# Reordering the start of the forward retention phase: second-tile transpose, its hi/lo split, and the decay tables around the first tile

A Trainium2 kernel in raw Bass, reviewed for correctness before it was run.

## The reference

~~~python
import jax, jax.numpy as jnp
from jax import lax
import numpy as np
D_MODEL = 1024
BATCH = 1
SEQ = 2048
DEPTH = 1
DEC_BATCH = 1
DEC_SEQ = 512
PAST_LEN = 128
MIX_WIDTH = D_MODEL
RET_WIDTH = MIX_WIDTH // 2
RET_HEADS = 4
RET_DK = RET_WIDTH // RET_HEADS
RET_DV = RET_WIDTH // RET_HEADS
RET_CHUNK = 128
MLA_HEADS = 8
MLA_D_NOPE = 64
MLA_D_ROPE = 32
MLA_D_V = (MIX_WIDTH - RET_WIDTH) // MLA_HEADS
MLA_Q_LORA = D_MODEL // 4
MLA_KV_LORA = D_MODEL // 8
MLA_BLOCK_Q = 128
N_EXPERTS = 16
EXPERT_FF = D_MODEL
EC_CAPACITY_FACTOR = 2
ROPE_BASE = 10000.0
LN_EPS = 1e-5
RMS_EPS = 1e-6
DN_ALPHA = (2.0 * DEPTH) ** 0.25
DN_BETA = (8.0 * DEPTH) ** -0.25
IN_COLS = 4 * RET_WIDTH + MLA_Q_LORA + MLA_KV_LORA + MLA_D_ROPE
kernel_name = "hymba_retnet_mla_ec_moe_encoder"
def layer_norm(x, w, b):
    xf = x.astype(jnp.float32)
    mu = jnp.mean(xf, axis=-1, keepdims=True)
    var = jnp.mean(jnp.square(xf - mu), axis=-1, keepdims=True)
    return ((xf - mu) * lax.rsqrt(var + LN_EPS) * w.astype(jnp.float32) + b.astype(jnp.float32)).astype(x.dtype)
def rms_norm(x, w):
    xf = x.astype(jnp.float32)
    ms = jnp.mean(jnp.square(xf), axis=-1, keepdims=True)
    return (xf * lax.rsqrt(ms + RMS_EPS) * w.astype(jnp.float32)).astype(x.dtype)
def rope(x):
    S, d = x.shape[1], x.shape[-1]
    inv = 1.0 / (ROPE_BASE ** (jnp.arange(0, d, 2, dtype=jnp.float32) / d))
    ang = jnp.arange(S, dtype=jnp.float32)[:, None] * inv[None, :]
    shape = (S,) + (1,) * (x.ndim - 3) + (d // 2,)
    cos = jnp.cos(ang).reshape(shape)
    sin = jnp.sin(ang).reshape(shape)
    xf = x.astype(jnp.float32)
    x1, x2 = xf[..., : d // 2], xf[..., d // 2:]
    return jnp.concatenate([x1 * cos - x2 * sin, x2 * cos + x1 * sin], axis=-1).astype(x.dtype)
def retention_one_direction(q, k, v, log_gamma, strict):
    B, H, S, dk = q.shape
    dv = v.shape[-1]
    C = RET_CHUNK
    n = S // C
    qc = q.reshape(B, H, n, C, dk)
    kc = k.reshape(B, H, n, C, dk)
    vc = v.reshape(B, H, n, C, dv)
    pos = jnp.arange(C, dtype=jnp.float32)
    diff = pos[:, None] - pos[None, :]
    mask = (diff > 0) if strict else (diff >= 0)
    decay = jnp.where(mask[None], jnp.exp(log_gamma[:, None, None] * jnp.maximum(diff, 0.0)[None]), 0.0)
    scores = jnp.einsum('bhncd,bhnmd->bhncm', qc, kc) * decay[None, :, None]
    o_intra = jnp.einsum('bhncm,bhnme->bhnce', scores, vc)
    k_w = jnp.exp(log_gamma[:, None] * (C - 1 - pos)[None, :])
    kv = jnp.einsum('bhncd,bhnce->nbhde', kc * k_w[None, :, None, :, None], vc)
    chunk_decay = jnp.exp(log_gamma * C)[None, :, None, None]
    def step(state, kv_c):
        return chunk_decay * state + kv_c, state
    _, prev = lax.scan(step, jnp.zeros((B, H, dk, dv), q.dtype), kv)
    q_w = jnp.exp(log_gamma[:, None] * (pos + 1.0)[None, :])
    o_cross = jnp.einsum('bhncd,nbhde->bhnce', qc * q_w[None, :, None, :, None], prev)
    return (o_intra + o_cross).reshape(B, H, S, dv)
def bidirectional_retention(q, k, v, log_gamma_fwd, log_gamma_bwd):
    fwd = retention_one_direction(q, k, v, log_gamma_fwd, False)
    flip = lambda t: jnp.flip(t, axis=2)
    bwd = flip(retention_one_direction(flip(q), flip(k), flip(v), log_gamma_bwd, True))
    return fwd + bwd
def mla_attention(q_nope, q_rope, k_nope, k_rope, v):
    B, S, H, _ = q_nope.shape
    nb = S // MLA_BLOCK_Q
    scale = (MLA_D_NOPE + MLA_D_ROPE) ** -0.5
    def to_blocks(t):
        return jnp.moveaxis(t.reshape((B, nb, MLA_BLOCK_Q) + t.shape[2:]), 1, 0)
    def block(args):
        qn, qr = args
        s = (jnp.einsum('bqhd,bkhd->bhqk', qn, k_nope)
             + jnp.einsum('bqhd,bkd->bhqk', qr, k_rope)).astype(jnp.float32) * scale
        p = jax.nn.softmax(s, axis=-1).astype(v.dtype)
        return jnp.einsum('bhqk,bkhd->bqhd', p, v)
    out = lax.map(block, (to_blocks(q_nope), to_blocks(q_rope)))
    return jnp.moveaxis(out, 0, 1).reshape(B, S, H * MLA_D_V)
def token_mixer(x, w_in, ret_decay_fwd, ret_decay_bwd, ret_gn_w, mla_q_norm_w, mla_w_uq,
                mla_kv_norm_w, mla_w_ukv, mla_out_norm_w, w_out):
    B, S, _ = x.shape
    proj = x @ w_in
    sizes = [RET_WIDTH, RET_WIDTH, RET_WIDTH, RET_WIDTH, MLA_Q_LORA, MLA_KV_LORA, MLA_D_ROPE]
    offsets = np.cumsum(sizes)[:-1].tolist()
    rq, rk, rv, rg, cq, ckv, kr = jnp.split(proj, offsets, axis=-1)
    rq = rope(rq.reshape(B, S, RET_HEADS, RET_DK))
    rk = rope(rk.reshape(B, S, RET_HEADS, RET_DK)) * (RET_DK ** -0.5)
    rv = rv.reshape(B, S, RET_HEADS, RET_DV)
    to_bhsd = lambda t: jnp.transpose(t, (0, 2, 1, 3)).astype(jnp.float32)
    o = bidirectional_retention(to_bhsd(rq), to_bhsd(rk), to_bhsd(rv),
                                jax.nn.log_sigmoid(ret_decay_fwd.astype(jnp.float32)),
                                jax.nn.log_sigmoid(ret_decay_bwd.astype(jnp.float32)))
    o = jnp.transpose(o, (0, 2, 1, 3))
    mu = jnp.mean(o, axis=-1, keepdims=True)
    var = jnp.mean(jnp.square(o - mu), axis=-1, keepdims=True)
    o = ((o - mu) * lax.rsqrt(var + LN_EPS)).reshape(B, S, RET_WIDTH) * ret_gn_w.astype(jnp.float32)
    ret_out = jax.nn.silu(rg) * o.astype(x.dtype)
    q = (rms_norm(cq, mla_q_norm_w) @ mla_w_uq).reshape(B, S, MLA_HEADS, MLA_D_NOPE + MLA_D_ROPE)
    q_nope, q_rope = q[..., :MLA_D_NOPE], rope(q[..., MLA_D_NOPE:])
    kv = (rms_norm(ckv, mla_kv_norm_w) @ mla_w_ukv).reshape(B, S, MLA_HEADS, MLA_D_NOPE + MLA_D_V)
    k_nope, v = kv[..., :MLA_D_NOPE], kv[..., MLA_D_NOPE:]
    k_rope = rope(kr)
    mla_out = rms_norm(mla_attention(q_nope, q_rope, k_nope, k_rope, v), mla_out_norm_w)
    return jnp.concatenate([ret_out, mla_out], axis=-1) @ w_out
def expert_choice_moe(x2d, w_router, w_gate, w_up, w_down):
    n, D = x2d.shape
    cap = EC_CAPACITY_FACTOR * n // N_EXPERTS
    affinity = jax.nn.softmax((x2d @ w_router).astype(jnp.float32), axis=-1)
    gates, idx = lax.top_k(affinity.T, cap)
    xe = x2d[idx]
    h = jax.nn.silu(jnp.einsum('ecd,edf->ecf', xe, w_gate)) * jnp.einsum('ecd,edf->ecf', xe, w_up)
    ye = jnp.einsum('ecf,efd->ecd', h, w_down) * gates[..., None].astype(x2d.dtype)
    return jnp.zeros_like(x2d).at[idx.reshape(-1)].add(ye.reshape(-1, D))
def encoder_layer(x, w_in, ret_decay_fwd, ret_decay_bwd, ret_gn_w, mla_q_norm_w, mla_w_uq,
                  mla_kv_norm_w, mla_w_ukv, mla_out_norm_w, w_out, ln1_w, ln1_b,
                  w_router, w_gate, w_up, w_down, ln2_w, ln2_b):
    mix = token_mixer(x, w_in, ret_decay_fwd, ret_decay_bwd, ret_gn_w, mla_q_norm_w, mla_w_uq,
                      mla_kv_norm_w, mla_w_ukv, mla_out_norm_w, w_out)
    x = layer_norm(DN_ALPHA * x + mix, ln1_w, ln1_b)
    B, S, D = x.shape
    moe = expert_choice_moe(x.reshape(B * S, D), w_router, w_gate, w_up, w_down).reshape(B, S, D)
    return layer_norm(DN_ALPHA * x + moe, ln2_w, ln2_b)
def setup_inputs(seed: int = 0) -> dict:
    key = jax.random.key(seed)
    ks = jax.random.split(key, 24)
    f32 = jnp.float32
    nrm = lambda k, shape, scale: jax.random.normal(k, shape, f32) * scale
    decay_base = jnp.asarray(np.log(2.0 ** (5 + np.arange(RET_HEADS)) - 1.0), f32)
    return {
        "x_prompt": nrm(ks[0], (BATCH, SEQ, D_MODEL), 1.0),
        "x_sample": nrm(ks[1], (DEC_BATCH, DEC_SEQ, D_MODEL), 1.0),
        "w_in": nrm(ks[2], (DEPTH, D_MODEL, IN_COLS), D_MODEL ** -0.5),
        "ret_decay_fwd": decay_base[None] + nrm(ks[3], (DEPTH, RET_HEADS), 0.1),
        "ret_decay_bwd": decay_base[None] + nrm(ks[4], (DEPTH, RET_HEADS), 0.1),
        "ret_gn_w": 1.0 + nrm(ks[5], (DEPTH, RET_WIDTH), 0.01),
        "mla_q_norm_w": 1.0 + nrm(ks[6], (DEPTH, MLA_Q_LORA), 0.01),
        "mla_w_uq": nrm(ks[7], (DEPTH, MLA_Q_LORA, MLA_HEADS * (MLA_D_NOPE + MLA_D_ROPE)), MLA_Q_LORA ** -0.5),
        "mla_kv_norm_w": 1.0 + nrm(ks[8], (DEPTH, MLA_KV_LORA), 0.01),
        "mla_w_ukv": nrm(ks[9], (DEPTH, MLA_KV_LORA, MLA_HEADS * (MLA_D_NOPE + MLA_D_V)), MLA_KV_LORA ** -0.5),
        "mla_out_norm_w": 1.0 + nrm(ks[10], (DEPTH, MLA_HEADS * MLA_D_V), 0.01),
        "w_out": nrm(ks[11], (DEPTH, MIX_WIDTH, D_MODEL), MIX_WIDTH ** -0.5 * DN_BETA),
        "ln1_w": 1.0 + nrm(ks[12], (DEPTH, D_MODEL), 0.01),
        "ln1_b": nrm(ks[13], (DEPTH, D_MODEL), 0.01),
        "w_router": nrm(ks[14], (DEPTH, D_MODEL, N_EXPERTS), D_MODEL ** -0.5),
        "w_gate": nrm(ks[15], (DEPTH, N_EXPERTS, D_MODEL, EXPERT_FF), D_MODEL ** -0.5),
        "w_up": nrm(ks[16], (DEPTH, N_EXPERTS, D_MODEL, EXPERT_FF), D_MODEL ** -0.5),
        "w_down": nrm(ks[17], (DEPTH, N_EXPERTS, EXPERT_FF, D_MODEL), EXPERT_FF ** -0.5 * DN_BETA),
        "ln2_w": 1.0 + nrm(ks[18], (DEPTH, D_MODEL), 0.01),
        "ln2_b": nrm(ks[19], (DEPTH, D_MODEL), 0.01),
    }
def reference(x_prompt, x_sample, w_in, ret_decay_fwd, ret_decay_bwd, ret_gn_w, mla_q_norm_w, mla_w_uq,
              mla_kv_norm_w, mla_w_ukv, mla_out_norm_w, w_out, ln1_w, ln1_b, w_router, w_gate, w_up,
              w_down, ln2_w, ln2_b):
    y_prompt = x_prompt
    y_sample = x_sample
    for l in range(DEPTH):
        layer_params = (w_in[l], ret_decay_fwd[l], ret_decay_bwd[l], ret_gn_w[l], mla_q_norm_w[l], mla_w_uq[l],
                        mla_kv_norm_w[l], mla_w_ukv[l], mla_out_norm_w[l], w_out[l], ln1_w[l], ln1_b[l],
                        w_router[l], w_gate[l], w_up[l], w_down[l], ln2_w[l], ln2_b[l])
        y_prompt = encoder_layer(y_prompt, *layer_params)
        y_sample = encoder_layer(y_sample, *layer_params)
    return (y_prompt, y_sample)
_drawn_inputs = setup_inputs
def setup_inputs(seed=0):
    import zlib
    import numpy as np
    out = dict(_drawn_inputs(seed))
    spreads = {}
    factors = {'ret_gn_w': 8.0,
     'mla_q_norm_w': 8.0,
     'mla_kv_norm_w': 7.296,
     'mla_out_norm_w': 8.0,
     'ln1_w': 4.835,
     'ln1_b': 5.082,
     'ln2_w': 5.783,
     'ln2_b': 5.681}
    for name, (base, spread) in spreads.items():
        noise = np.random.default_rng([zlib.crc32(name.encode()), seed]).standard_normal(out[name].shape)
        drawn = base * np.exp(spread * noise) if base else spread * noise
        out[name] = __import__('jax').numpy.asarray(drawn.astype(out[name].dtype))
    for name, factor in factors.items():
        out[name] = (out[name] * factor).astype(out[name].dtype)
    return out
~~~

## The kernel before

This version passed the check below.

Parts that the change does not touch are left out, as marked.

~~~python
from contextlib import ExitStack
import concourse.bass as bass
from concourse import mybir
F32 = mybir.dt.float32
F32R = mybir.dt.float32r
BF16 = mybir.dt.bfloat16
F16 = mybir.dt.float16
I32 = mybir.dt.int32
ALU = mybir.AluOpType
ACT = mybir.ActivationFunctionType
AX = mybir.AxisListType.X
P = 128
D = 1024
DK = D // P
SEQ_P, SEQ_S = 2048, 512
T = SEQ_P + SEQ_S
NT = T // P
NTP = SEQ_P // P
RH, RD = 4, 128
RW = RH * RD
QL, KVL, KR = 256, 128, 32
LAT = QL + KVL + KR
MH, MN, MV = 8, 64, 64
E, FF = 16, 1024
CAP_P, CAP_S = 2 * SEQ_P // E, 2 * SEQ_S // E
ALPHA = 2.0 ** 0.25
LN_EPS, RMS_EPS = 1e-5, 1e-6
RSCALE = float(RD) ** -0.5
MSCALE = float(MN + KR) ** -0.5
C_ID, C_TRI, C_D1, C_D2 = 0, 128, 256, 384
C_POS = 512
C_KEEP = C_POS + 4
C_IOTA = C_KEEP + 2 * NT
C_TOK = C_IOTA + CAP_P
C_W = C_TOK + 2 * NT
def wait_from_one(eng, sem, n):
    if isinstance(n, int) and n <= 0:
        return
    eng.wait_ge(sem, n)
def wait_apart(eng, sem, n, passed):
    eng.wait_ge(sem, n).then_inc(passed, 1)
def mm3(pe, out, a, b, first, last):
    pe.matmul(out, a[0], b[0], start=first, stop=False)
    pe.matmul(out, a[0], b[1], start=False, stop=False)
    return pe.matmul(out, a[1], b[0], start=False, stop=last)
# ... lines 46 to 53 left out
class Core:
# ... lines 55 to 58 left out
    def sem(self, name):
        self.counted.append(self.nc.alloc_semaphore(name))
# ... lines 61 to 65 left out
def setup_phase(c, ctx):
    nc = c.nc
    gap = lambda n, width: ctx.enter_context(nc.sbuf_tensor(n, [P, width], F32))
    gap("gap_const", 32)
    c.const = ctx.enter_context(nc.sbuf_tensor("const", [P, C_W], F32))
    gap("gap_shared", 40)
    c.ident = c.const[:, C_ID:C_ID + P]
    c.shared = ctx.enter_context(nc.sbuf_tensor("shared", [P, 9 * D + DK], F32))
    c.psum = ctx.enter_context(nc.psum_tensor("psum", [P, 8, 512], F32))
    c.decayT = ctx.enter_context(nc.sbuf_tensor("decayT", [P, RH, P], F32))
    c.kw = ctx.enter_context(nc.sbuf_tensor("kw", [P, RH, 2], F32))
    c.qw = ctx.enter_context(nc.sbuf_tensor("qw", [P, 2, RH], F32))
    c.cd = ctx.enter_context(nc.sbuf_tensor("cd", [P, 2, RH], F32))
    c.lg = ctx.enter_context(nc.sbuf_tensor("lg", [P, 2, RH], F32))
# ... lines 80 to 99 left out
def early_weights(c):
    W = RW + LAT
    return [c.shared[:, at:at + W] for at in (2 * W, 2 * W + 3 * RW, 2 * W + 6 * RW, 0, W)]
def retention_forward_phase(c):
    nc, d = c.nc, c.d
    W = 3 * RW
    d["xT"] = nc.dram_tensor("xT", (NT, P, 2, D), F32, kind="Internal").ap()
    with ExitStack() as ph:
        sb = lambda n, s, dt=F32: ph.enter_context(nc.sbuf_tensor(n, s, dt))
        w_hi, w_lo = sb("wa_hi", [P, DK, W], F32R), sb("wa_lo", [P, DK, W], F32R)
        load_w, w_make_hi, w_make_lo, w_ready = split_weights(c, ph, "wa", d["w_in"][:, 0:W], w_hi, w_lo, W, 4)
        decays, de, dz, dzz, dacc, dtmp = (sb(n, [P, 2 * RH]) for n in ("dx", "de", "dz", "dzz", "dacc", "dtmp"))
        arg, arg2 = sb("arg", [P, RH, P]), sb("arg2", [P, 6, RH])
        sb("gap_xaT", [P, 56])
        const_in, ln_steps, exps, tables = (c.sem(n) for n in ("const_in", "ln_steps", "exp_steps", "tables"))
        LN_STEPS, ARG_STEPS = 2 + 5 + 20 + 3, 2 * RH + 5
        x = [c.shared[:, (6 + b) * D:(7 + b) * D] for b in range(2)]
# ... lines 117 to 140 left out
        B_Q, B_K, B_V = 2, 3, 4
# ... lines 142 to 151 left out
        def edge(t):
            if isinstance(t, int):
                return t >= 1, t < NT, t + 1 < NT
            return True, True, True
        with nc.Block() as block:
            @block.sync
            def _(sp):
# ... lines 159 to 167 left out
                def slot(t, b):
                    before, now, after = edge(t)
                    if isinstance(t, int) and t == NT - 2:
                        sp.wait_ge(w_ready, DK)
                        for k, dst in enumerate(early_weights(c)):
                            sp.dma_start(dst, d["w_in"][k * P:(k + 1) * P, W:W + RW + LAT]).then_inc(early_in, 16)
                    if not isinstance(t, int) or 0 < t < NT - 1:
                        sp.wait_ge(s["x_turned"], t)
                        sp.wait_ge(s["k_rotated"], t)
                        sp.dma_start(x[1 - b][:], rows[t + 1]).then_inc(x_in[1 - b], 16)
                        sp.dma_start(rt[1 - b][:].rearrange("p a n -> p (a n)"), rope_rows[t + 1]
                                     ).then_inc(x_in[1 - b], 16)
                    if now:
                        sp.wait_ge(s["x_lo_made"], t + 1)
                        sp.dma_start(d["xT"][t], xT[b][:].rearrange("p a k n -> p a (k n)").bitcast(F32)
# ... lines 183 to 195 left out
            def _(pe):
                def turn(t, b, arrived):
                    pe.wait_ge(x_in[b], arrived)
                    wait_from_one(pe, s["x_hi_made"], t)
# ... lines 200 to 211 left out
                def slot(t, b):
                    if isinstance(t, int) and t == 0:
                        project_first()
                        return
                    before, now, after = edge(t)
                    o = 1 - b
                    if now:
                        pe.wait_ge(s["x_hi_made"], t + 1)
                        pe.wait_ge(s["x_lo_made"], t + 1)
                        project(t, b, 0, B_Q, s["q_projected"], s["q_rotated"])
                    if before:
                        pe.wait_ge(s["q_rotated"], t)
                        pe.wait_ge(s["k_rotated"], t)
                        if not isinstance(t, int) or t >= 2:
                            pe.wait_ge(s["o_made"], t - 1)
                        for h in range(RH):
# ... lines 228 to 230 left out
                        ins.then_inc(s["qk_turned"], 1)
                    if now:
                        project(t, b, 1, B_K, s["k_projected"], s["k_rotated"])
                    if before:
# ... lines 235 to 245 left out
                        ins.then_inc(s["kv_made"], 1)
                    if after:
                        turn(t + 1, o, t * 16 + (32 if b == 0 else 48))
                    if now:
                        project(t, b, 2, B_V, s["v_projected"], s["v_copied"])
                    if before:
                        pe.wait_ge(s["masked"], t)
                        for h in range(RH):
                            ins = pe.matmul(ps[:, 7, h * P:(h + 1) * P], probs[:, h, :], v_[o][:, h, :],
                                            start=True, stop=True)
                        ins.then_inc(s["mixed"], 1)
                        pe.wait_ge(s["state_made"], t)
                        pe.wait_ge(s["kvb_copied"], t)
                        for h in range(RH):
                            ins = pe.matmul(ps[:, 5, h * P:(h + 1) * P], rec[o][:, 0, h, :], state[o][:, h, :],
                                            start=True, stop=True)
                        ins.then_inc(s["crossed"], 1)
                def project_first():
                    pe.wait_ge(s["x_hi_made"], 1)
                    pe.wait_ge(s["x_lo_made"], 1)
                    for k in range(DK):
                        pe.wait_ge(w_ready, k + 1)
                        for g, done in enumerate((s["q_projected"], s["k_projected"], s["v_projected"])):
                            cols = slice(g * RW, (g + 1) * RW)
                            ins = mm3(pe, ps[:, B_Q + g, :], (x_hi[0][:, k, :], x_lo[0][:, k, :]),
                                      (w_hi[:, k, cols], w_lo[:, k, cols]), k == 0, k == DK - 1)
                            if k == DK - 1:
                                ins.then_inc(done, 1)
                    turn(1, 1, 32)
                pe.wait_ge(s["state_zeroed"], 1)
                pe.wait_ge(const_in, 48)
                turn(0, 0, 32)
                per_tile(pe, slot)
            @block.scalar
            def _(a):
                a.wait_ge(ln_steps, 2)
                a.activation(de[:], dtmp[:], ACT.Exp).then_inc(exps, 1)
                def take_x_hi(t, b):
                    a.wait_ge(s["x_turned"], t + 1)
                    a.activation(x_hi[b].rearrange("p k n -> p (k n)"),
                                 ps[:, 0:2, :].rearrange("p a n -> p (a n)"), ACT.Copy).then_inc(s["x_hi_made"], 1)
                def slot(t, b):
                    before, now, after = edge(t)
                    o = 1 - b
                    if before:
                        a.wait_ge(s["qk_turned"], t)
                        if not isinstance(t, int) or t >= 3:
                            a.wait_ge(rec_out[o], t * 8 - (16 if b == 0 else 8))
                        a.activation(rec[o][:, 0, :, :], ps[:, 5, :].rearrange("p (h e) -> p h e", h=RH), ACT.Copy
                                     ).then_inc(s["qT_copied"], 1)
                        a.activation(flat(kT[:]), ps[:, 6, :], ACT.Copy).then_inc(s["kT_copied"], 1)
                        a.wait_ge(s["kv_made"], t)
                        a.activation(flat(rec[o][:, 1, :, :]), ps[:, 6, :], ACT.Copy).then_inc(s["kvb_copied"], 1)
                    if after:
                        if not isinstance(t, int) or t >= 1:
                            a.wait_ge(xT_out[o], t * 8 + (0 if b == 0 else 8))
                        take_x_hi(t + 1, o)
                    if now:
                        a.wait_ge(s["v_projected"], t + 1)
                        a.activation(flat(v_[b][:]), ps[:, B_V, :], ACT.Copy).then_inc(s["v_copied"], 1)
                take_x_hi(0, 0)
                w_make_hi(a)
                a.wait_ge(ln_steps, LN_STEPS + ARG_STEPS)
                a.activation(arg[:], arg[:], ACT.Exp).then_inc(exps, 1)
                a.activation(arg2[:], arg2[:], ACT.Exp).then_inc(exps, 1)
                a.wait_ge(exps, 3)
                a.activation(c.decayT[:], arg[:], ACT.Copy, scale=RSCALE).then_inc(tables, 1)
                a.activation(c.kw[:].rearrange("p h a -> p a h"), arg2[:, 0:2, :], ACT.Copy, scale=RSCALE).then_inc(tables, 1)
                a.activation(c.qw[:], arg2[:, 2:4, :], ACT.Copy).then_inc(tables, 1)
                a.activation(c.cd[:], arg2[:, 4:6, :], ACT.Copy).then_inc(tables, 1)
                per_tile(a, slot)
            @block.vector
            def _(v):
                for b in range(2):
                    ins = v.memset(state[b][:], 0.0)
                ins.then_inc(s["state_zeroed"], 1)
                steps = [0]
                def step(ins):
                    steps[0] += 1
                    ins.then_inc(ln_steps, 1)
                    v.wait_ge(ln_steps, steps[0])
                def make_logs():
                    v.wait_ge(const_in, 48)
                    step(v.tensor_scalar(dtmp[:], decays[:], -1.0, None, ALU.mult))
                    step(v.tensor_tensor(dtmp[:], dtmp[:], decays[:], ALU.min))
                    v.wait_ge(exps, 1)
                    step(v.tensor_scalar(dtmp[:], de[:], 2.0, None, ALU.add))
                    step(v.reciprocal(dacc[:], dtmp[:]))
                    step(v.tensor_tensor(dz[:], de[:], dacc[:], ALU.mult))
                    step(v.tensor_tensor(dzz[:], dz[:], dz[:], ALU.mult))
                    step(v.memset(dacc[:], 1.0 / 21))
                    for k in range(19, 0, -2):
                        step(v.tensor_tensor(dtmp[:], dacc[:], dzz[:], ALU.mult))
                        step(v.tensor_scalar(dacc[:], dtmp[:], 1.0 / k, None, ALU.add))
                    step(v.tensor_tensor(dtmp[:], dacc[:], dz[:], ALU.mult))
                    step(v.tensor_scalar(dz[:], decays[:], 0.0, None, ALU.min))
                    lgf = c.lg[:].rearrange("p a h -> p (a h)")
                    step(v.scalar_tensor_tensor(out=lgf, in0=dtmp[:], scalar=-2.0, in1=dz[:], op0=ALU.mult, op1=ALU.add))
                def make_exponents():
                    pos = lambda j: c.const[:, C_POS + j:C_POS + j + 1]
                    for h in range(RH):
                        step(v.tensor_scalar(arg[:, h, :], c.const[:, C_D1:C_D1 + P], c.lg[:, 0, h:h + 1], None, ALU.mult))
                        step(v.scalar_tensor_tensor(out=arg[:, h, :], in0=c.const[:, C_D2:C_D2 + P],
                                                    scalar=c.lg[:, 1, h:h + 1], in1=arg[:, h, :],
                                                    op0=ALU.mult, op1=ALU.add))
                    for j in range(4):
                        step(v.tensor_scalar(arg2[:, j, :], c.lg[:, j % 2, :], pos(j), None, ALU.mult))
                    step(v.tensor_scalar(arg2[:, 4:6, :], c.lg[:], float(P), None, ALU.mult))
                def take_x_lo(t, b):
                    v.wait_ge(s["x_hi_made"], t + 1)
                    v.tensor_tensor(x_lo[b].rearrange("p k n -> p (k n)"),
                                    ps[:, 0:2, :].rearrange("p a n -> p (a n)"),
                                    x_hi[b].rearrange("p k n -> p (k n)").bitcast(F32), ALU.subtract
                                    ).then_inc(s["x_lo_made"], 1)
                def rotate(t, b, bank, out, projected, turning, rotated, last_rotated, last):
                    v.wait_ge(projected, t + 1)
                    wait_from_one(v, last_rotated, last)
                    src = ps[:, bank, :].rearrange("p (h e) -> p h e", h=RH)
                    v.tensor_tensor(rot[:], src, bc(rt[b][:, 0, :], 1, [P, RH, RD]), ALU.mult)
                    half = RD // 2
                    for j in range(2):
                        ins = v.tensor_tensor(rot2[:, :, j * half:(j + 1) * half],
                                              src[:, :, (1 - j) * half:(2 - j) * half],
                                              bc(rt[b][:, 1, j * half:(j + 1) * half], 1, [P, RH, half]), ALU.mult)
                    ins.then_inc(turning, 1)
                    v.wait_ge(turning, t + 1)
                    v.tensor_tensor(out[:], rot[:], rot2[:], ALU.add).then_inc(rotated, 1)
                def slot(t, b):
                    before, now, after = edge(t)
                    o = 1 - b
                    if now:
                        rotate(t, b, B_Q, q[b], s["q_projected"], s["q_turning"], s["q_rotated"], s["k_rotated"], t)
                        rotate(t, b, B_K, k_[b], s["k_projected"], s["k_turning"], s["k_rotated"], s["q_rotated"], t + 1)
                    if before:
                        v.wait_ge(s["scored"], t)
                        v.tensor_tensor(flat(probs[:]), ps[:, 7, :], flat(c.decayT[:]), ALU.mult
                                        ).then_inc(s["masked"], 1)
                        keep = c.const[:, bass.ds(t + (C_KEEP - 1), 1)]
                        v.scalar_tensor_tensor(out=decayed[:], in0=state[o][:], scalar=keep,
                                               in1=bc(c.cd[:, 0, :], 2, [P, RH, RD]), op0=ALU.mult, op1=ALU.mult
                                               ).then_inc(s["state_decayed"], 1)
                        v.wait_ge(s["kv_made"], t)
                        v.wait_ge(s["state_decayed"], t)
                        v.scalar_tensor_tensor(out=flat(state[b][:]), in0=ps[:, 5, :], scalar=keep,
                                               in1=flat(decayed[:]), op0=ALU.mult, op1=ALU.add
                                               ).then_inc(s["state_made"], 1)
                    if after:
                        take_x_lo(t + 1, o)
                    if now:
                        if isinstance(t, int) and t == 0:
                            v.wait_ge(tables, 4)
                        v.wait_ge(s["v_copied"], t + 1)
                        for f in range(2):
                            ins = v.tensor_tensor(vw[b][:, :, f, :], v_[b][:], bc(c.kw[:, :, f], 2, [P, RH, RD]),
                                                  ALU.mult)
                        ins.then_inc(s["v_weighted"], 1)
                    if before:
                        v.wait_ge(s["crossed"], t)
                        v.tensor_tensor(weighted[:], ps[:, 5, :].rearrange("p (h e) -> p h e", h=RH),
                                        bc(c.qw[:, 0, :], 2, [P, RH, RD]), ALU.mult).then_inc(s["cross_weighted"], 1)
                        v.wait_ge(s["cross_weighted"], t)
                        if not isinstance(t, int) or t >= 3:
                            v.wait_ge(rec_out[o], t * 8 - (16 if b == 0 else 8))
                        v.tensor_tensor(rec[o][:, 2, :, :], ps[:, 7, :].rearrange("p (h e) -> p h e", h=RH),
                                        weighted[:], ALU.add).then_inc(s["o_made"], 1)
                make_logs()
                take_x_lo(0, 0)
                w_make_lo(v)
                make_exponents()
                per_tile(v, slot)
def retention_backward_phase(c, latents):
    nc, d = c.nc, c.d
    W0, W = 3 * RW, RW + LAT
    cq_hi, cq_lo, ckv_hi, ckv_lo, krT = latents
    c.w_then_q = ExitStack()
    big = c.big = c.w_then_q.enter_context(nc.sbuf_tensor("w_then_q", [P, DK * W], F32R))
    PREP0, NRAW = 5, 14
    LAST = NT + 5
    PREP_BANK = (6, 7, 0, 1)
    d["kn"] = nc.dram_tensor("kn", (2, MH * MN, T), F32, kind="Internal").ap()
    d["kr"] = nc.dram_tensor("kr", (2, KR, T), F32, kind="Internal").ap()
    d["qn"] = nc.dram_tensor("qn", (2, MH * MN, T), F32, kind="Internal").ap()
    d["qr"] = nc.dram_tensor("qr", (2, MH * KR, T), F32, kind="Internal").ap()
    d["v"] = nc.dram_tensor("v", (2, NT, P, MH * MV), F32, kind="Internal").ap()
    with ExitStack() as ph:
        sb = lambda n, s, dt=F32: ph.enter_context(nc.sbuf_tensor(n, s, dt))
        taken = [0]
        def shared(n):
            taken[0] += n
            return c.shared[:, taken[0] - n:taken[0]]
        w_hi, w_lo = big[:].rearrange("p (k n) -> p k n", k=DK), sb("wb_lo", [P, DK, W], F32R)
        uq_hi, uq_lo = sb("uq_hi", [P, 2, D], F32R), sb("uq_lo", [P, 2, D], F32R)
        raw_more = [shared(W)[:, 0:W] for b in range(2)] + [sb("wb_stage2", [P, W + 32])[:, 0:W]]
        rt = [sb(f"rope_kr{b}", [P, 2, KR]) for b in range(4)]
        rec = [shared(3 * RW).rearrange("p (a h e) -> p a h e", a=3, h=RH) for b in range(2)]
        decayed, weighted, o = (shared(RW).rearrange("p (h e) -> p h e", h=RH) for b in range(3))
# ... lines 442 to 464 left out
        HOMES, LATE_HOMES = 8, (3, 4, 5, 6, 7, 2)
# ... lines 466 to 468 left out
        FIRST_RAW = (6, 4, 7, 2, 3, 0, 1, 5)
# ... lines 470 to 537 left out
        with nc.Block() as block:
# ... lines 539 to 628 left out
            def _(g):
# ... lines 630 to 633 left out
                k_hi, q_hi = cq_hi[:, 1, :], big[:, 0:T]
                KQ, first = MN + KR, slice(0, 512)
                g.dma_start(k_hi[0:MN, :].bitcast(F32), d["kn"][0, 0:MN, :]).then_inc(c.head0_in, 16)
                g.dma_start(k_hi[MN:KQ, :].bitcast(F32), d["kr"][0]).then_inc(c.head0_in, 16)
                wait_stored(g, NT + 1, "Q")
                g.dma_start(q_hi[0:MN, first].bitcast(F32), d["qn"][0, 0:MN, first]).then_inc(c.head0_in, 16)
                wait_stored(g, NT + 2, "R")
                g.dma_start(q_hi[MN:KQ, first].bitcast(F32), d["qr"][0, 0:KR, first]).then_inc(c.head0_in, 16)
            @block.tensor
            def _(pe):
# ... lines 644 to 683 left out
                def project_first():
                    pe.wait_ge(x_in[0], 32)
                    for k in range(DK):
                        pe.wait_ge(s["w_lo_made"], k + 1)
                        x_k, first, last = (x_hi[0][:, k, :], x_lo[0][:, k, :]), k == 0, k == DK - 1
                        gate_ins = mm3(pe, ps[:, 2, :], x_k, (w_hi[:, k, 0:RW], w_lo[:, k, 0:RW]), first, last)
                        lat_ins = mm3(pe, ps[:, 3, 0:LAT], x_k, (w_hi[:, k, RW:W], w_lo[:, k, RW:W]), first, last)
                    gate_ins.then_inc(s["gate_projected"], 1)
                    lat_ins.then_inc(s["lat_projected"], 1)
                project_first()
                pe.wait_ge(s["state_zeroed"], 1)
                for u in range(LAST):
                    now, before, prep = u < NT, 1 <= u <= NT, u >= PREP0
                    b = u % 2
                    if now:
                        pe.wait_ge(rec_in[b], 16 * (u // 2 + 1))
                        wait_from_one(pe, s["state_made"], u)
# ... lines 701 to 709 left out
                    if prep:
                        prepare(u, "V")
                    if now and u >= 1:
                        project_gate(u, 1)
                    if prep:
                        prepare(u, "K")
                    if before:
# ... lines 717 to 722 left out
                        pe.transpose(ps[0:KR, 5, 3 * P:4 * P], lat[1 - b][:, 3 * P:LAT], c.ident
                                     ).then_inc(s["lat_turned"], 1)
                    if now:
                        wait_from_one(pe, s["lat_normed"], u)
                        wait_from_one(pe, s["kr_turning"], u)
                        if u >= 1:
                            project_lat(u, 0)
                    if prep:
                        prepare(u, "Q")
                    if now and u >= 1:
                        project_lat(u, 1)
                    if prep:
                        prepare(u, kinds(preps(u)[1])[3])
            @block.scalar
            def _(a):
# ... lines 738 to 760 left out
                for u in range(LAST):
                    now, before, prep = u < NT, 1 <= u <= NT, u >= PREP0
                    b = u % 2
                    if prep:
                        take_hi(u, "V")
                    if now:
                        a.wait_ge(s["gate_projected"], u + 1)
                        if u >= 2:
# ... lines 769 to 772 left out
                    if before:
# ... lines 774 to 780 left out
                        for k in range(3):
                            dst = (cq_ring[k][i % 2] if k < 2 else ckv_ring[i % 2])[0][:, cols]
                            ins = a.activation(dst, ps[:, 5, k * P:(k + 1) * P], ACT.Copy, scale=lw[:, k:k + 1])
                        ins.then_inc(s["lat_hi_made"], 1)
                        if u >= 3:
# ... lines 786 to 788 left out
                    if prep:
                        take_hi(u, "Q")
                    if now:
                        a.wait_ge(s["lat_projected"], u + 1)
                        wait_from_one(a, s["var_made"], u)
# ... lines 794 to 808 left out
            def _(v):
# ... lines 810 to 836 left out
                for u in range(LAST):
                    now, before, prep = u < NT, 1 <= u <= NT, u >= PREP0
                    b = u % 2
                    if now:
                        v.wait_ge(s["crossed"], u + 1)
                        wait_from_one(v, s["o_made"], u)
                        if u == 0:
                            v.wait_ge(s["w_lo_made"], 3)
                        v.tensor_tensor(weighted[:], ps[:, 4, :].rearrange("p (h e) -> p h e", h=RH),
                                        bc(c.qw[:, 1, :], 2, [P, RH, RD]), ALU.mult).then_inc(s["cross_weighted"], 1)
                        keep = c.const[:, C_KEEP + NT + tile(u):C_KEEP + NT + tile(u) + 1]
                        wait_from_one(v, s["state_made"], u)
                        v.scalar_tensor_tensor(out=decayed[:], in0=state[b][:], scalar=keep,
                                               in1=bc(c.cd[:, 1, :], 2, [P, RH, RD]), op0=ALU.mult, op1=ALU.mult
                                               ).then_inc(s["state_decayed"], 1)
                        v.wait_ge(s["cross_weighted"], u + 1)
# ... lines 853 to 881 left out
                    if prep:
                        take_lo(u, "Q")
                    if now:
                        v.wait_ge(s["squared"], u + 1)
                        v.wait_ge(s["aggregated"], u + 1)
# ... lines 887 to 943 left out
NB = T // 512
SLOTS = 4 * 8 + 2
UNITS = 4 * 8 + 2
BLOCK_OF = [j // 8 for j in range(SLOTS)]
PREP_MISC = 2 * NB + 3 + 1
# ... lines 949 to 977 left out
def attention_phase(c, latents):
    nc, d = c.nc, c.d
    ps = c.psum
    KQ = MN + KR
    AHEAD = 14
    LATE = 2
    FIRST = AHEAD - LATE
    TOTAL = MH * SLOTS
    d["max_row"] = nc.dram_tensor("max_row", (2, 512), F32, kind="Internal").ap()
    starts = [(h * SLOTS + 8 * qb, h, qb) for h in range(MH) for qb in range(NB)]
    with ExitStack() as ph:
        sb = lambda n, s, dt=F32: ph.enter_context(nc.sbuf_tensor(n, s, dt))
# ... lines 990 to 992 left out
        VW = 2 * MV + 2
# ... lines 994 to 1014 left out
        AHEAD_LOADS = {SLOTS * (n // 2 + 1) + 22 + 2 * (n % 2): n for n in range(DK)}
        FIRST_CAT = SLOTS * (MH - 1) + 20
# ... lines 1017 to 1022 left out
        NBH = NB * MH
# ... lines 1024 to 1027 left out
        WHOLE = NBH - 2
# ... lines 1029 to 1044 left out
        with nc.Block() as block:
# ... lines 1046 to 1116 left out
            def _(pe):
# ... lines 1118 to 1156 left out
                def mix(g):
                    h, j = g // SLOTS, g % SLOTS
                    b = h % 2
                    first, last = j % 8 == 0, j in (7, 15, 23, 31, 33)
                    if j == 0:
                        pe.wait_ge(v_in[b], 32 * (h // 2 + 1))
                        pe.wait_ge(s["constant_rows"], 1 + 4 * (b + 1))
                    if first:
                        wait_from_one(pe, s["o_taken"], block_no(g))
                    pe.wait_ge(s["lo_made"], g + 1)
                    for z in range(2):
                        pe.matmul(ps[0:MV + 1, 7, :], vals[b][:, key_tile(j) + z, MV:2 * MV + 1], p_lo[g % 4][:, z, :],
                                  start=first and z == 0, stop=last and z == 1)
                    for z in range(2):
                        ins = pe.matmul(ps[:, 4, :], vals[b][:, key_tile(j) + z, 0:2 * MV], p_hi[g % 4][:, z, :],
                                        start=first and z == 0, stop=last and z == 1)
                    ins.then_inc(s["mixed"], 1)
                def turn_out(n, units):
# ... lines 1175 to 1197 left out
                for g in range(-AHEAD, TOTAL + 3):
# ... lines 1199 to 1202 left out
                    if 0 <= g + LATE < TOTAL:
                        score(g + LATE, 1)
                    if g + AHEAD < TOTAL and g not in turn_slot:
                        unit(g + AHEAD)
                    if 0 <= g < TOTAL:
# ... lines 1208 to 1211 left out
            def _(a):
                def exponentials(g):
                    a.wait_ge(s["scored"], g + 1)
                    src = ps[:, 2 * (g % 2):2 * (g % 2) + 2, :]
                    wait_p_free(a, g)
                    a.activation(p_hi[g % 4], src, ACT.Exp, scale=MSCALE).then_inc(s["hi_made"], 1)
                    a.wait_ge(s["hi_made"], g + 1)
                    a.activation(src, src, ACT.Exp, scale=MSCALE).then_inc(s["raw_made"], 1)
                def take_out(n):
                    a.wait_ge(s["mixed"], last_of[n] + 1)
# ... lines 1222 to 1352 left out
def output_phase(c, aff):
    nc, d, ps = c.nc, c.d, c.psum
    with ExitStack() as ph:
        sb = lambda n, s, dt=F32: ph.enter_context(nc.sbuf_tensor(n, s, dt))
# ... lines 1357 to 1391 left out
        LAST = NT - 1
# ... lines 1393 to 1406 left out
        def is_first(u):
            return isinstance(u, int) and u == 0
        def there(u, k):
            return True if not isinstance(u, int) else 0 <= u + k < NT
        with nc.Block() as block:
            @block.sync
# ... lines 1413 to 1443 left out
            def _(pe):
                def turn(u, b):
                    pe.wait_ge(s["scaled"], u + 1)
                    wait_from_one(pe, s["weighted"], u)
# ... lines 1448 to 1467 left out
                def turn_resid(u, b):
                    pe.wait_ge(s["resid_made"], u)
                    if isinstance(u, int) and u == 1:
                        pe.wait_ge(s["parts_taken"], 1)
                    wait_from_one(pe, s["left_made"], u - 1)
# ... lines 1473 to 1483 left out
                def route_parts(u):
                    if isinstance(u, int) and u == 1:
                        pe.wait_ge(s["split_made"], 4)
                    pe.wait_ge(s["r_lo_made"], u)
# ... lines 1488 to 1518 left out
                def project_first():
                    pe.wait_ge(s["lo_a_made"], 1)
                    for k in range(DK):
# ... lines 1522 to 1530 left out
                        if k == 4:
                            sum_router()
                            turn(1, 1)
                def slot(u, b):
                    if isinstance(u, int) and u == 0:
# ... lines 1536 to 1551 left out
            def _(a):
                def scale(u, b, arrived):
                    wait_from_one(a, cat_in[b], arrived)
                    a.activation(junk[:], cat[b][:, RW:D], ACT.Square, accum_out=sq[:]).then_inc(s["squared"], 1)
                    a.wait_ge(s["ms_made"], u + 1)
                    a.activation(mroot[:], ms[:], ACT.Sqrt).then_inc(s["rooted"], 1)
                    a.wait_ge(s["mrstd_made"], u + 1)
                    a.activation(cat[b][:, RW:D], cat[b][:, RW:D], ACT.Copy, scale=mrstd[:]).then_inc(s["scaled"], 1)
                def make_hi(u, b):
                    a.wait_ge(s["weighted"], u + 1)
# ... lines 1562 to 1567 left out
                def slot(u, b):
# ... lines 1569 to 1593 left out
                    if isinstance(u, int) and u == NT:
                        early, late = aff[:, 0:LAST * E], aff[:, LAST * E:NT * E]
                        a.wait_ge(s["shifted"], 1)
                        a.activation(early, early, ACT.Exp).then_inc(s["exped"], 1)
                        a.wait_ge(s["shifted"], 2)
                        a.activation(late, late, ACT.Exp).then_inc(s["exped"], 1)
                    if there(u, -1):
                        a.wait_ge(s["x1_made"], u)
                        if not isinstance(u, int) or u >= 3:
                            a.wait_ge(stored[1 - b], (u - 1) * 16 - (0 if b == 1 else 16))
                        a.activation(x1a[1 - b][:], x1[1 - b][:], ACT.Copy, scale=ALPHA).then_inc(s["alpha_made"], 1)
                def w_make_hi(k):
                    a.activation(w_hi[:, k, :], wo_raw(c, k), ACT.Copy).then_inc(s["w_hi_made"], 1)
# ... lines 1607 to 1803 left out
def moe_phase(c, slot_no, vals):
    nc, d, ps = c.nc, c.d, c.psum
    CH = 2048
    SL = CAP_P + CAP_S
    ST = [(0, P), (1, P), (2, CAP_S)]
    STEPS, CHUNKS = 6, 12
    NF = FF // P
    TURNS = [(0, 3), (0, 6), (1, 1), (1, 3), (1, 5), (1, 7), (2, 1), (2, 3)]
    Y_BANK = [[4, 5, 6], [0, 1, 3]]
    T_BANK = [7, 2]
    FIRST_BANK = [7, 4, 5, 6, 1, 3, 7, 4]
    NTZ = NT + 2
    BITS = 30
    PIECE, PIECES_FROM = 256, 12
    ROWS_P = 96
    BIG = 4096.0
# ... lines 1820 to 1822 left out
    with ExitStack() as ph:
        sb = lambda n, s, dt=F32: ph.enter_context(nc.sbuf_tensor(n, s, dt))
# ... lines 1825 to 1831 left out
        LO = SL + CAP_S
# ... lines 1833 to 1867 left out
        HOME = [0, 1, 2, 3, 4, 5, 3, 4, 5, 6, 7, 8, 0, 1, 2, 9, 10, 11, 12, 13, 3, 4, 5]
        xg = halves[5:8]
        last = E - 1
        NB_ROWS, NALL = NT + 3, NT + 6
        NEARLY, NLOADED, NSTEPS = 6, 9, 14
        ADD_SLOT = {(0, 0): 15, (0, 1): 17, (0, 2): 18, (1, 0): 20, (1, 1): 21, (1, 2): 22}
        PART_SLOT = [ADD_SLOT[0, 2] - 1, ADD_SLOT[1, 2] - 1]
# ... lines 1875 to 1913 left out
        with nc.Block() as block:
# ... lines 1915 to 2050 left out
            def _(pe):
# ... lines 2052 to 2062 left out
                def find_places():
# ... lines 2064 to 2073 left out
                    for m in range(2):
# ... lines 2075 to 2081 left out
                        ins.then_inc(s["ranked"], 1)
                def turn(e, k, banks=None):
                    if k == 0:
                        pe.wait_ge(s["gathered"], e * 48 + 48)
# ... lines 2086 to 2159 left out
            def _(a):
# ... lines 2161 to 2234 left out
                def take_part(half):
                    a.wait_ge(s["y_scored"], last * 6 + 3 * half + 3)
                    a.activation(y_part[:, half, :], ps[P - CAP_S:P, Y_BANK[half][2], :], ACT.Copy,
                                 scale=gate[0:CAP_S, 2:3]).then_inc(s["part_taken"], 1)
                def last_body():
                    for step in range(4):
# ... lines 2241 to 2561 left out
def build(nc, shapes, phases=99):
    d = {}
    for name, shape in shapes.items():
        d[name] = nc.dram_tensor("in_" + name, shape, F32, kind="ExternalInput").ap()
    d["out"] = nc.dram_tensor("out", (T, D), F32, kind="ExternalOutput").ap()
    d["ret"] = nc.dram_tensor("ret", (NT, P, RW), F32, kind="Internal").ap()
    d["o"] = nc.dram_tensor("o", (NT, P, MH, MV), F32, kind="Internal").ap()
    d["x1"] = nc.dram_tensor("x1", (T, D), F32, kind="Internal").ap()
    d["acc"] = nc.dram_tensor("acc", (T, D), F32, kind="Internal").ap()
    d["rec"] = nc.dram_tensor("rec", (NT, P, 3 * RW), F32, kind="Internal").ap()
    c = Core(nc, d)
    with ExitStack() as ctx:
# ... lines 2574 to 2576 left out
        if phases >= 2:
            c.clear_semaphores()
            kv_side = ctx.enter_context(ExitStack())
            lat = [kv_side.enter_context(nc.sbuf_tensor(n, sh, dt)) for n, sh, dt in (
# ... lines 2581 to 2587 left out
        if phases >= 4:
            aff, slot_no = (ctx.enter_context(nc.sbuf_tensor(n, [P, NT * E], F32)) for n in ("aff", "slot_no"))
            vals = ctx.enter_context(nc.sbuf_tensor("vals", [P, NT, E, 5], BF16))
# ... lines 2591 to 2655 left out
~~~

## The change

The change shortens the start of the forward retention phase. TensorE transposes tile 1 as soon as the first tile's Q projection is complete, so ScalarE and VectorE can split tile 1 into hi and lo parts while the K and V projections finish. The decay exponents and the tables made from them leave the path between the weight split and the first tile. They are now built inside slot 0, just before `kw` is first needed.

~~~diff
--- before.py
+++ after.py
@@ -270,9 +270,10 @@
                             ins = mm3(pe, ps[:, B_Q + g, :], (x_hi[0][:, k, :], x_lo[0][:, k, :]),
                                       (w_hi[:, k, cols], w_lo[:, k, cols]), k == 0, k == DK - 1)
                             if k == DK - 1:
                                 ins.then_inc(done, 1)
-                    turn(1, 1, 32)
+                            if k == DK - 1 and g == 0:
+                                turn(1, 1, 32)
                 pe.wait_ge(s["state_zeroed"], 1)
                 pe.wait_ge(const_in, 48)
                 turn(0, 0, 32)
                 per_tile(pe, slot)
@@ -302,18 +303,22 @@
                         take_x_hi(t + 1, o)
                     if now:
                         a.wait_ge(s["v_projected"], t + 1)
                         a.activation(flat(v_[b][:]), ps[:, B_V, :], ACT.Copy).then_inc(s["v_copied"], 1)
+                    if isinstance(t, int) and t == 0:
+                        make_tables()
+                def make_tables():
+                    a.wait_ge(ln_steps, LN_STEPS + ARG_STEPS)
+                    a.activation(arg[:], arg[:], ACT.Exp).then_inc(exps, 1)
+                    a.activation(arg2[:], arg2[:], ACT.Exp).then_inc(exps, 1)
+                    a.wait_ge(exps, 3)
+                    a.activation(c.decayT[:], arg[:], ACT.Copy, scale=RSCALE).then_inc(tables, 1)
+                    a.activation(c.kw[:].rearrange("p h a -> p a h"), arg2[:, 0:2, :], ACT.Copy, scale=RSCALE
+                                 ).then_inc(tables, 1)
+                    a.activation(c.qw[:], arg2[:, 2:4, :], ACT.Copy).then_inc(tables, 1)
+                    a.activation(c.cd[:], arg2[:, 4:6, :], ACT.Copy).then_inc(tables, 1)
                 take_x_hi(0, 0)
                 w_make_hi(a)
-                a.wait_ge(ln_steps, LN_STEPS + ARG_STEPS)
-                a.activation(arg[:], arg[:], ACT.Exp).then_inc(exps, 1)
-                a.activation(arg2[:], arg2[:], ACT.Exp).then_inc(exps, 1)
-                a.wait_ge(exps, 3)
-                a.activation(c.decayT[:], arg[:], ACT.Copy, scale=RSCALE).then_inc(tables, 1)
-                a.activation(c.kw[:].rearrange("p h a -> p a h"), arg2[:, 0:2, :], ACT.Copy, scale=RSCALE).then_inc(tables, 1)
-                a.activation(c.qw[:], arg2[:, 2:4, :], ACT.Copy).then_inc(tables, 1)
-                a.activation(c.cd[:], arg2[:, 4:6, :], ACT.Copy).then_inc(tables, 1)
                 per_tile(a, slot)
             @block.vector
             def _(v):
                 for b in range(2):
@@ -372,10 +377,14 @@
                     v.tensor_tensor(out[:], rot[:], rot2[:], ALU.add).then_inc(rotated, 1)
                 def slot(t, b):
                     before, now, after = edge(t)
                     o = 1 - b
+                    first = isinstance(t, int) and t == 0
                     if now:
                         rotate(t, b, B_Q, q[b], s["q_projected"], s["q_turning"], s["q_rotated"], s["k_rotated"], t)
+                    if first:
+                        take_x_lo(1, 1)
+                    if now:
                         rotate(t, b, B_K, k_[b], s["k_projected"], s["k_turning"], s["k_rotated"], s["q_rotated"], t + 1)
                     if before:
                         v.wait_ge(s["scored"], t)
                         v.tensor_tensor(flat(probs[:]), ps[:, 7, :], flat(c.decayT[:]), ALU.mult
@@ -388,12 +397,13 @@
                         v.wait_ge(s["state_decayed"], t)
                         v.scalar_tensor_tensor(out=flat(state[b][:]), in0=ps[:, 5, :], scalar=keep,
                                                in1=flat(decayed[:]), op0=ALU.mult, op1=ALU.add
                                                ).then_inc(s["state_made"], 1)
-                    if after:
+                    if after and not first:
                         take_x_lo(t + 1, o)
                     if now:
-                        if isinstance(t, int) and t == 0:
+                        if first:
+                            make_exponents()
                             v.wait_ge(tables, 4)
                         v.wait_ge(s["v_copied"], t + 1)
                         for f in range(2):
                             ins = v.tensor_tensor(vw[b][:, :, f, :], v_[b][:], bc(c.kw[:, :, f], 2, [P, RH, RD]),
@@ -410,9 +420,8 @@
                                         weighted[:], ALU.add).then_inc(s["o_made"], 1)
                 make_logs()
                 take_x_lo(0, 0)
                 w_make_lo(v)
-                make_exponents()
                 per_tile(v, slot)
 def retention_backward_phase(c, latents):
     nc, d = c.nc, c.d
     W0, W = 3 * RW, RW + LAT
~~~

## The check

The check is the build for the chip, then a run in the instruction-level simulator with its race detector on. The run must end, and the outputs must be finite and agree with the reference within bounds. The ways it can end:

A. it passes
B. a data race: two accesses to the same memory (SBUF, PSUM or DRAM) that nothing orders, a PSUM bank conflict among them
C. a semaphore race: a wait that different increments can meet, or an increment or clear that is not ordered with a wait and can change what the wait sees
D. deadlock or hang: instructions wait on each other for ever, whether the build finds the cycle, the simulator stops, or the run times out
E. NaN or inf turns up in an output or on the way
F. wrong values: finite, but they differ from the reference by more than the check allows
G. a read of memory that was never written or still holds another tile's data, or an access out of bounds
H. the build refuses the kernel: no space, an operand or instruction that the hardware rules do not allow, or a check of the builder such as low-precision accumulation
I. the chip stops the program with an error

## The review, before the run

The risk is in ordering: no arithmetic, shape or dtype changes. Each moved piece is traced below.

**TensorE, `turn(1, 1, 32)` inside `project_first`.**
- It is now issued after the last Q matmul and before the last K and V triples.
- Its visible waits are `x_in[1] >= 32` and `x_hi_made >= 1`. `project_first` has already waited for `x_hi_made` and `x_lo_made` at 1.
- Tile 1's load must come from the sync prelude, because `slot` loads `rows[t + 1]` only from t = 1. It therefore cannot depend on the K or V projection.
- The split reads the transposed tile from banks 0 and 1. The open accumulations are in `B_K` = 3 and `B_V` = 4. The PSUM page of the Trainium skill confines a start flag's clearing to the bank being written, so those sums survive.

**ScalarE and VectorE on banks 0 and 1.**
- `take_x_hi(1, 1)` waits for `x_turned >= 2`, and `take_x_lo(1, 1)` waits for `x_hi_made >= 2`.
- Meanwhile TensorE writes banks 3 and 4 and VectorE's Q rotation reads bank 2, so no bank is shared.
- The next writer of banks 0 and 1 is `turn(2, 0)` in slot 1. That slot first waits for both `x_hi_made` and `x_lo_made` at 2.

**`x_hi` and `x_lo` reuse.**
- The early split writes index 1, which has no earlier reader.
- Index 0 is overwritten only after `x_turned >= 3`. TensorE reaches that after the last K and V matmuls of `project_first`.
- The store of `xT[1]` still waits for `x_lo_made >= 2`.

**New overlap.** `x_lo_made` can reach 2 before K of tile 0 is rotated, so TensorE may enter slot 1 earlier.
- The Q projection overwrites bank 2, guarded by the `q_rotated` argument at 1.
- The Q and K transposes wait for `q_rotated` and `k_rotated` at 1.
- The K projection is given `k_rotated` and the V projection `v_copied`.
- `rot` and `rot2` are still protected by the `last_rotated` waits. `take_x_lo` touches neither.

**Table counts.**
- `make_logs` takes 2 + 5 + 20 + 3 = 30 steps. `make_exponents` takes 8 + 4 + 1 = 13.
- ScalarE waits for `LN_STEPS + ARG_STEPS` = 43, and only VectorE increments `ln_steps`.
- `exps` goes 1, then 3. `tables` receives four increments, and VectorE waits for 4 before reading `c.kw`.
- The visible readers of `decayT`, `cd` and `qw` are VectorE in slot 1 and later, behind the same wait. `c.lg` and `c.const` are ready from `make_logs`.

**Deadlock.**
- ScalarE's slot 0 order is hi split (needs `x_turned` 2), V copy (needs `v_projected` 1), then tables (needs 43 steps).
- VectorE's order is rotate Q, lo split, rotate K, exponents, then waits for `tables` and `v_copied`.
- TensorE supplies `x_turned` 2 and all three projections without waiting on any rotation. ScalarE does the V copy before blocking on the exponents. There is no cycle.

**Loop and closure.** `first` and ScalarE's `t == 0` test both need an int t. `make_exponents` and `make_tables` are therefore emitted once, outside any register-valued trip. `if after and not first` keeps exactly one lo split per tile. `make_tables` is defined before `per_tile` calls `slot`.

**Rope and input buffers.** `rt[1]` is ordered by the `x_in[1] >= 32` wait followed by `q_projected` 2. The reload of `x[1]` waits for `x_turned` and `k_rotated` at 2.

**Least trusted.** The bodies of `turn` and `project`, and the buffer list, are hidden. If `project` did not wait on its last argument, the earlier slot 1 would rest on its wait for `x_lo_made` at 2, which follows the Q rotation on VectorE, to keep the Q projection off bank 2. The argument is passed explicitly in every call, to guard the bank that is written. A hidden alias of `arg` with `rot`, `q` or `k_` would matter, but it would already have raced in the old order. `arg` also has its own allocation.

Chances: A 93%, B 3%, C 1%, D 1%, E 0.3%, F 0.7%, G 0.5%, H 0.4%, I 0.1%.

Forecast: A

## The result

The version passed the check. It also gave the right result on a Trainium2 chip.

## Which parts matter

Each of these was run through the same check:

- the change without its part at lines 274 to 274 (from `turn(1, 1, 32)`) of the kernel before: passed the check
- the change without its part at lines 306 to 315 (from `take_x_hi(0, 0)`) of the kernel before: deadlocked ("DeadlockException: Deadlock detected! / simulate(): machine quiescent with 17 timeline(s) still parked — deadlock: /   core 0 I-1000: parked on DeviceAcquire { device: Engine { engine: Activation, component: WAIT_STAGE }, role: OTHER, parts: DeviceParts { mask: 65535, mode: 0 } }")

## Why

The change holds because no moved wait needs an increment that itself stands behind that wait, and every count is unchanged.

**The tables and the tile 1 split.** This is the tightest spot, and the run with a part left out decides it.
- VectorE's code order is `make_logs()`, `take_x_lo(0, 0)`, `w_make_lo(v)`, then slot 0. Slot 0 holds the Q rotation, `take_x_lo(1, 1)`, the K rotation, `make_exponents()`, then `v.wait_ge(tables, 4)`.
- `take_x_lo(1, 1)` waits for `x_hi_made` at 2. ScalarE's first increment comes from `take_x_hi(0, 0)`, the second from `take_x_hi(t + 1, o)` in its slot 0.
- ScalarE's table wait is `a.wait_ge(ln_steps, LN_STEPS + ARG_STEPS)`, which is 30 + 13 = 43. Only VectorE raises `ln_steps`, and `make_logs` supplies 30.
- After the change, ScalarE's slot 0 does the hi split, then the V copy, then `make_tables()`. The hi split is issued before the wait for 43, so VectorE gets past `take_x_lo(1, 1)` and reaches the last 13 steps.

With the ScalarE part at lines 306 to 315 left out, the table wait stands before `per_tile(a, slot)` again, ahead of the hi split of tile 1. ScalarE then waits for 43 while VectorE, at 30, waits at `take_x_lo(1, 1)`, ahead of `make_exponents()`. Each waits for something that the other issues later. That run deadlocked, with an Activation instruction among those parked. The message does not name the semaphore; the cycle is read from the code. Calling `make_tables()` before `take_x_hi(t + 1, o)` in slot 0 would give the same cycle (not run).

**The early transpose.** `turn(1, 1, 32)` is guarded by `k == DK - 1 and g == 0`, so it is issued once, with the K and V sums in banks 3 and 4 still open. The split reads `ps[:, 0:2, :]`, so the transpose lands in banks 0 and 1. The Trainium skill's PSUM page confines the clearing done by a start flag to the written bank, so the open sums stay. Without `g == 0` the tile would be turned three times and `x_turned` would run ahead (not run). Leaving this part out passed, so it is not needed for correctness; VectorE merely waits longer.

**One lo split per tile.** `if after and not first` removes the split that slot 0 used to issue further down. Without it `x_lo_made` would stay one too high. TensorE's wait for `x_lo_made` at t + 1 could then pass before the tile was split (not run).

**Reuse in slot 1.** `x_lo_made` may now reach 2 before K of tile 0 is rotated. TensorE's transposes in slot 1 still wait for `q_rotated` and `k_rotated` at 1. Its K and V projections are passed `s["k_rotated"]` and `s["v_copied"]`. `turn(2, 0)` in slot 1 follows waits for both splits at 2.

**Later table readers.** VectorE reads `c.kw` after `v.wait_ge(tables, 4)` in slot 0. Its printed reads of `decayT`, `cd` and `qw` come after that wait in program order. ScalarE's `a.wait_ge(exps, 3)` still separates its own exponentials from the copies that read them.

No run settles how much time is saved, or whether ScalarE's part could have been made without VectorE's. The body of `project` and most of `turn` are left out above, so the waits not printed are inferred from their arguments and from the passing runs.

## On a chip

The check's race detector looks in the simulator for unordered accesses, PSUM bank conflicts among them; on the chip, the Trainium skill's PSUM page says, such a collision is reported as an error and is not stalled. Here the version also gave the right result on a Trainium2 chip. Nothing shown measures the time saved.

## The review in hindsight

The forecast was right. The deciding step was the deadlock paragraph, which set out both engines' slot 0 orders: "hi split (needs `x_turned` 2), V copy (needs `v_projected` 1), then tables (needs 43 steps)" against "rotate Q, lo split, rotate K, exponents".

One weakness lies in what was picked out as the reason. The review's sentence "ScalarE does the V copy before blocking on the exponents" is true, but VectorE issues the exponents before it waits for `v_copied`, so that order is not what prevents a cycle. What matters is that the hi split of tile 1 stands before the wait for 43. The run without the ScalarE part deadlocked on the loss of that order, while the review gave its least trust to the hidden bodies of `turn` and `project` and the hidden buffer list.

## What to carry to other kernels

When work that two engines hand back and forth is moved later on one engine, list both engines' orders and find each wait's increment in the other's code. Here, with ScalarE's half of the move left out, its table wait came before the hi split that VectorE needed first, and the run deadlocked. A part that only starts work earlier can be optional, as the early transpose was, while VectorE's move of the exponents into slot 0 could not stand without ScalarE's move of the table wait.
